# A change to a kernel

A Trainium2 kernel in Tile. Each change is traced through the code before it is run; then its result is given, and at the end why.

## The inputs

From the reference program:

~~~python
D_MODEL = 2048
BATCH = 1
SEQ = 256
DEPTH = 1
HEAD_DIM = 128
SB_HEADS = 6
SB_BLOCK = 128
DIL_GROUPS = ((128, 1), (512, 4), (2048, 16))
DIL_HEADS_PER_GROUP = 2
DIL_HEADS = DIL_HEADS_PER_GROUP * len(DIL_GROUPS)
GLA_HEADS = 4
GLA_DK = 128
GLA_DV = 256
GLA_GATE_RANK = 16
GLA_GATE_TAU = 16.0
GLA_CHUNK = 64
N_BRANCH = 3
D_FF = -(-8 * D_MODEL // (3 * 256)) * 256
N_MOD = 6
EPS = 1e-6
SB_W = SB_HEADS * HEAD_DIM
DIL_W = DIL_HEADS * HEAD_DIM
DIL_OUT_W = DIL_HEADS_PER_GROUP * HEAD_DIM
GLA_QK_W = GLA_HEADS * GLA_DK
GLA_V_W = GLA_HEADS * GLA_DV
IN_SPLITS = (SB_W, SB_W, SB_W, DIL_W, DIL_W, DIL_W, GLA_QK_W, GLA_QK_W, GLA_V_W, GLA_V_W, GLA_GATE_RANK, N_BRANCH * D_MODEL)
IN_WIDTH = sum(IN_SPLITS)
kernel_name = "hybrid_sb_dilated_gla_adaln_block"
_drawn_inputs = setup_inputs
def setup_inputs(seed: int = 0) -> dict:
    key = jax.random.key(seed)
    ks = jax.random.split(key, 20)
    L, D = DEPTH, D_MODEL
    def normal(k, shape, scale):
        return jax.random.normal(k, shape, jnp.float32) * scale
    return {
        "x": normal(ks[0], (BATCH, SEQ, D), 1.0),
        "c": normal(ks[1], (BATCH, D), 1.0),
        "w_ada": normal(ks[2], (L, D, N_MOD * D), 0.5 * D ** -0.5),
        "b_ada": normal(ks[3], (L, N_MOD * D), 0.02),
        "norm1_gain": 1.0 + normal(ks[4], (L, D), 0.02),
        "norm2_gain": 1.0 + normal(ks[5], (L, D), 0.02),
        "w_in": normal(ks[6], (L, D, IN_WIDTH), D ** -0.5),
        "sb_q_gain": 1.0 + normal(ks[7], (L, HEAD_DIM), 0.02),
        "sb_k_gain": 1.0 + normal(ks[8], (L, HEAD_DIM), 0.02),
        "dil_q_gain": 1.0 + normal(ks[9], (L, HEAD_DIM), 0.02),
        "dil_k_gain": 1.0 + normal(ks[10], (L, HEAD_DIM), 0.02),
        "w_gla_a": normal(ks[11], (L, GLA_GATE_RANK, GLA_QK_W), GLA_GATE_RANK ** -0.5),
        "b_gla_a": normal(ks[12], (L, GLA_QK_W), 0.02),
        "gla_out_gain": 1.0 + normal(ks[13], (L, GLA_DV), 0.02),
        "w_br_sb": normal(ks[14], (L, SB_W, D), SB_W ** -0.5),
        "w_br_dil": normal(ks[15], (L, DIL_OUT_W, D), DIL_OUT_W ** -0.5),
        "w_br_gla": normal(ks[16], (L, GLA_V_W, D), GLA_V_W ** -0.5),
        "w_out": normal(ks[17], (L, D, D), D ** -0.5),
        "w_ffn_in": normal(ks[18], (L, D, 2 * D_FF), D ** -0.5),
        "w_ffn_out": normal(ks[19], (L, D_FF, D), D_FF ** -0.5),
    }
def setup_inputs(seed=0):
    import zlib
    import numpy as np
    out = dict(_drawn_inputs(seed))
    spreads = {}
    factors = {'norm1_gain': 8.0,
     'norm2_gain': 8.0,
     'sb_q_gain': 28.673,
     'sb_k_gain': 30.827,
     'dil_q_gain': 8.0,
     'dil_k_gain': 8.0,
     'w_gla_a': 2.965,
     'b_gla_a': 41.957,
     'gla_out_gain': 8.0}
    for name, (base, spread) in spreads.items():
        noise = np.random.default_rng([zlib.crc32(name.encode()), seed]).standard_normal(out[name].shape)
        drawn = base * np.exp(spread * noise) if base else spread * noise
        out[name] = __import__('jax').numpy.asarray(drawn.astype(out[name].dtype))
    for name, factor in factors.items():
        out[name] = (out[name] * factor).astype(out[name].dtype)
    return out
~~~

## The kernel

This version passes the check below. Parts that the changes do not touch are left out, as marked.

~~~python
from contextlib import ExitStack, contextmanager, nullcontext
import numpy as np
import concourse.bass as bass
import concourse.tile as tile
from concourse import mybir
from concourse.masks import make_identity
from concourse._compat import with_exitstack
F32 = mybir.dt.float32
F32R = mybir.dt.float32r
U8 = mybir.dt.uint8
AF = mybir.ActivationFunctionType
ALU = mybir.AluOpType
AX = mybir.AxisListType
P = 128
T = 256
NT = T // P
D = 2048
KC = D // P
DFF = 5632
NB = 512
EPS = 1e-6
COL_A = 7680
COL_G = 7696
N_SB = 6
N_DIL = 6
N_GLA = 4
SEG_SHIFT1, SEG_SCALE1, SEG_GATE1, SEG_SHIFT2, SEG_SCALE2, SEG_GATE2 = range(6)
RATE_IN, RATE_MID, RATE_FFN = 0.8, 0.6, 0.4
DEFER = 4
AHEAD = 4000
WARM = (22, 43, 10, 3)
FIN = 13
GROUPS = ((0, 3), (3, 7), (7, 11), (11, 16))
PIECES = ((0, 3), (3, 4), (7, 4), (11, 2), (13, 3))
GLA_LEVELS = (1, 2, 4, 8, 16, 32, 64)
NFF = 11
RANK = 16
ROW_N1, ROW_N2, ROW_SBQ, ROW_SBK, ROW_DILQ, ROW_DILK, ROW_GB, ROW_GG = 16, 32, 48, 49, 50, 51, 52, 56
def shape_constants():
    i = np.arange(P)
    low = (i[:, None] > i[None, :]).astype(np.float32)
    causal = (i[:, None] < i[None, :]).astype(np.float32)
    t = np.concatenate([np.broadcast_to(i[:, None], (P, P)), np.broadcast_to(i[:, None] + P, (P, 2 * P))], axis=1)
    s = np.broadcast_to(np.concatenate([i, i, i + P])[None, :], (P, 3 * P))
    delta = t - s
    dist = []
    for window, dil in ((128, 1), (512, 4), (2048, 16)):
        ok = (delta >= 0) & (delta % dil == 0) & (delta <= window)
        dist.append(np.where(ok, delta, 1e30).astype(np.float32))
    dist = np.stack(dist, axis=1)
    masks = []
    for lv in GLA_LEVELS:
        seg = (i[:, None] // (2 * lv)) == (i[None, :] // (2 * lv))
        masks.append(seg & ((i[:, None] // lv) % 2 == 0) & ((i[None, :] // lv) % 2 == 1))
    masks.append(i[:, None] == i[None, :])
    masks = np.stack(masks, axis=1).astype(np.float32)
    return {"k_low": low, "k_causal": causal, "k_dist": dist, "k_lvl": masks}
@with_exitstack
def trunk(ctx: ExitStack, tc: tile.TileContext, I, out):
    nc = tc.nc
    const = ctx.enter_context(tc.tile_pool(name="const", bufs=1))
    slot = ctx.enter_context(tc.tile_pool(name="slot", bufs=1))
    wp = ctx.enter_context(tc.tile_pool(name="wp", bufs=4))
    sp = ctx.enter_context(tc.tile_pool(name="sp", bufs=3))
    psa = ctx.enter_context(tc.tile_pool(name="psa", bufs=4, space=bass.MemoryType.PSUM))
    psm = ctx.enter_context(tc.tile_pool(name="psm", bufs=4, space=bass.MemoryType.PSUM))
    far = ctx.enter_context(tc.tile_pool(name="far", bufs=1, space=bass.MemoryType.DRAM))
    uid = [0]
    def nm(base):
        uid[0] += 1
        return f"{base}_{uid[0]}"
    def S(tag, shape, dtype=F32):
        return slot.tile(shape, dtype, tag=tag, name=nm(tag))
    def small(shape, dtype=F32, bufs=8):
        return sp.tile(shape, dtype, tag="tiny", name=nm("tiny"), bufs=bufs)
    def scr(shape, dtype=F32):
        return sp.tile(shape, dtype, tag="scr", name=nm("scr"))
    def acc_bank(shape=None):
        return psa.tile(shape or [P, NB], F32, tag="acc", name=nm("acc"))
    def misc_bank(shape):
        return psm.tile(shape, F32, tag="misc", name=nm("misc"))
    @contextmanager
    def prio(offset=AHEAD):
        with tc.high_priority(offset=offset):
            start = tc.cur_priority
            yield
            n = tc.cur_priority - start
        tc.cur_priority += n
    state = {"rate": 0.0}
    bg = []
    after = []
    later = []
    def tick(n):
        state["due"] = state.get("due", 0.0) + n
        while state["due"] >= 1.0:
            state["due"] -= 1.0
            for work in (bg, after):
                if work and next(work[0], "end") == "end":
                    work.pop(0)
    def flush():
        while bg or after:
            tick(1)
    def load_weights(src, k0, k1, b, w=NB, spare=(), ahead=True, front=()):
        parts = []
        step = (2 * NB) // w
        with prio() if ahead else nullcontext():
            for ka in range(k0, k1, step):
                n = min(step, k1 - ka)
                raw = raw_tile(src, ka, b, n)
                i = len(spare) - (k1 - ka)
                if ka - k0 < len(front):
                    hi, lo = (S(tag, [P, step, w], F32R) for tag in front[ka - k0 : ka - k0 + 2])
                elif i >= 0:
                    hi = S(spare[i], [P, step, w], F32R)
                    lo = S(spare[i + 1], [P, step, w], F32R)
                else:
                    hi, lo = halves_room()
                with tc.issue_after(state["casts_after"]) if "casts_after" in state else nullcontext():
                    halve(hi[:, :n, :], lo[:, :n, :], raw[:, :n, :])
                give_back(raw)
                parts += [(hi[:, i, :], lo[:, i, :]) for i in range(n)]
        return parts
    free_rooms = [f"raw{i}" for i in range(4)]
    lent, kept_back = {}, set()
    def raw_tile(src, ka, b, n=2):
        tag = free_rooms.pop(0)
        raw = S(tag, [P, 2, NB])
        lent[id(raw)] = (tag, raw)
        nc.sync.dma_start(raw[:, :n, :], src[b][:, ka : ka + n, :])
        return raw
    def give_back(raw):
        tag, _ = lent.pop(id(raw))
        if tag in kept_back:
            kept_back.remove(tag)
        else:
            free_rooms.append(tag)
    def more_rooms(*tags):
        free_rooms.extend(tags)
    def fewer_rooms(*tags):
        for tag in tags:
            if tag in free_rooms:
                free_rooms.remove(tag)
            else:
                kept_back.add(tag)
    def halves_room():
        return [wp.tile([P, 2, NB], F32R, tag=tag, name=nm(tag), bufs=4) for tag in ("whi", "wlo")]
    def halve(hi, lo, raw):
        nc.scalar.copy(hi, raw)
        state["split"] = in_order(lo, raw, hi.bitcast(F32), op=ALU.subtract)
    def in_order(*args, **kw):
        with tc.issue_after(state["split"].ins) if "ordered" in state else nullcontext():
            return nc.vector.tensor_tensor(*args, **kw)
    def mm3(ps, lh, ll, rh, rl, start, stop, seeded=False):
        nc.tensor.matmul(ps, lh, rh, start=start, stop=False, skip_group_check=seeded)
        nc.tensor.matmul(ps, lh, rl, start=False, stop=False, skip_group_check=seeded)
        state["mm"] = nc.tensor.matmul(ps, ll, rh, start=False, stop=stop, skip_group_check=seeded)
    def block(pss, act, src, k0, k1, b, base=0, w=None, tiles=range(NT), go_on=False, more=False, seeded=False, steps={}):
        if w is None:
            w = load_weights(src, k0, k1, b)
        for k in range(k0, k1):
            if (k - k0) % 2 == 0 and tiles[-1] == NT - 1:
                tick(state["rate"])
            if k - k0 == DEFER and later:
                with tc.issue_after(state["mm"].ins), prio():
                    later.pop()()
            if k in steps:
                steps[k]()
            wh, wl = w[k - k0]
            for t in tiles:
                h, l = act(base + k, t)
                mm3(pss[t], h, l, wh, wl, k == k0 and not go_on, k == k1 - 1 and not more, seeded)
    def split_from_psum(hi, lo, ps):
        nc.scalar.copy(hi, ps)
        nc.vector.tensor_tensor(lo, ps, hi.bitcast(F32), op=ALU.subtract)
    ident = const.tile([P, P], F32, name="ident")
    make_identity(nc, ident)
    made = next(i for i in reversed(nc.cur_bb.bb.instructions) if i.engine == mybir.EngineType.Pool)
    eps_c = const.tile([P, 3], F32, name="eps_c")
    nc.vector.memset(eps_c[:, 2:3], 1.0)
    ones_r = const.tile([P, P], F32R, name="ones_r")
# ... lines 181 to 187 left out
    def by_chunk(name):
        return I[name].rearrange("o (k p) -> (o k) p", p=P)
    crow = S("H7", [P, P])
    nc.sync.dma_start(crow[0:KC, :], by_chunk("c"))
    c_ps = misc_bank([P, KC])
    c_turn = nc.tensor.transpose(c_ps, crow[:KC, :], ident[:KC, :KC])
    csil = const.tile([P, KC], F32, name="csil")
# ... lines 195 to 200 left out
    rows = S("H6", [P, P])
    brow = S("H5", [P, P])
    vec = const.tile([P, 58], F32, name="vec")
    bada = const.tile([P, 96], F32, name="bada")
    def load_vectors():
        nc.sync.dma_start(rows[16:32, :], by_chunk("norm1_gain"))
        nc.sync.dma_start(brow[0:96, :], by_chunk("b_ada"))
        nc.sync.dma_start(rows[32:48, :], by_chunk("norm2_gain"))
        with tc.issue_after(made):
            for r, name in (
                (ROW_SBQ, "sb_q_gain"),
# ... lines 212 to 219 left out
    def turn_vectors():
        cols_ps = misc_bank([P, 64])
        nc.tensor.transpose(cols_ps[:, :58], rows[:58, :], ident[:58, :58])
        nc.scalar.copy(vec, cols_ps[:, :58])
        bada_ps = misc_bank([P, 96])
        state["row_turn"] = nc.tensor.transpose(bada_ps, brow[:96, :], ident[:96, :96])
        nc.scalar.copy(bada, bada_ps)
    def rsqrt_parts(ss, inv_n, shape):
        v = small(shape)
        nc.vector.tensor_scalar(v, ss, inv_n, EPS, op0=ALU.mult, op1=ALU.add)
        y = small(shape)
        nc.scalar.activation(y, v, AF.Ln)
        nc.scalar.activation(y, y, AF.Exp, scale=-0.5)
        z = small(shape)
        nc.vector.scalar_tensor_tensor(z, y, y, v, op0=ALU.mult, op1=ALU.mult)
        nc.vector.tensor_scalar(z, z, -0.5, 1.5, op0=ALU.mult, op1=ALU.add)
        return y, z
    def rsqrt(ss, inv_n, shape):
        v = small(shape)
        nc.vector.tensor_scalar(v, ss, inv_n, EPS, op0=ALU.mult, op1=ALU.add)
        y = small(shape)
        nc.scalar.activation(y, v, AF.Ln)
        nc.scalar.activation(y, y, AF.Exp, scale=-0.5)
        z = small(shape)
        nc.vector.tensor_mul(z, y, y)
        nc.vector.tensor_mul(z, z, v)
        nc.vector.tensor_scalar(z, z, -0.5, 1.5, op0=ALU.mult, op1=ALU.add)
        nc.vector.tensor_mul(y, y, z)
        return y
    w_ada = I["ada_rest"]
    def ada_mac(acc, raw, k):
        c = csil[:, k : k + 1]
        if k == 0:
            nc.vector.tensor_scalar(acc, raw, c, None, op0=ALU.mult)
        else:
            nc.vector.scalar_tensor_tensor(acc, raw, c, acc, op0=ALU.mult, op1=ALU.add)
    ADA_TAGS = ("T4", "T5", "OS0", "OS1", "OS2", "OD")
    mod1 = const.tile([P, 2, KC], F32, name="mod1")
    def ada_group(k0, k1, tags=ADA_TAGS, between=None):
        n = k1 - k0
        sh, sc = mod1[:, 0, k0:k1], mod1[:, 1, k0:k1]
        count = 0
        pieces = -(-n // 4)
        for i in range(pieces):
            a = k0 + n * i // pieces
            m = k0 + n * (i + 1) // pieces - a
            w = m * P
            acc = S("ada", [P, 2, w])
            for k in range(KC):
                with prio():
                    raw = S(tags[count % len(tags)], [P, 2, w])
                    nc.sync.dma_start(raw, I[f"ada_{a}_{m}"][k])
                    with tc.issue_after(state["macs_after"]) if "macs_after" in state else nullcontext():
                        ada_mac(acc, raw, k)
                count += 1
                if k < KC - 1:
                    yield
            if between is not None:
                between()
            with prio():
                c = slice(a - k0, a - k0 + m)
                sums = small([P, 2, m])
                for j in range(2):
# ... lines 283 to 285 left out
            yield
        gains[GROUPS.index((k0, k1))] = (sh, sc)
    def column_sum(ps, acc):
        return nc.tensor.matmul(ps, acc, ones[:, 0:1], start=True, stop=True)
    def turned_sums(dst, acc, behind=None):
        n = dst.shape[1]
        ps = misc_bank([P, n, P])
        for i in range(n):
            with tc.issue_after(behind) if behind is not None else nullcontext():
                nc.tensor.transpose(ps[:, i, :], acc[:, i * P : (i + 1) * P], ident)
        nc.vector.reduce_sum(dst, ps, axis=AX.X)
    def finish_columns(ps, dst, seg, k0, gain_row=None):
        n = dst.shape[1]
        o = seg * KC + k0
        nc.vector.tensor_tensor(dst, ps, bada[:, o : o + n], op=ALU.add)
        if gain_row is not None:
            g = vec[:, gain_row + k0 : gain_row + k0 + n]
            state["finish"] = nc.vector.scalar_tensor_tensor(dst, dst, 1.0, g, op0=ALU.add, op1=ALU.mult)
    ring = {"tags": ("AR0", "AR1"), "n": 0}
    def araw(shape, dtype=F32):
        ring["n"] += 1
        return S(ring["tags"][ring["n"] % len(ring["tags"])], shape, dtype)
    macs = []
    def mac():
        acc, j, k, raw, done = macs.pop(0)
        with tc.issue_after(state["split"].ins):
            ada_mac(acc[j], raw, k)
        if done is not None:
            after.append(done)
    def ada_segment_steps(acc, seg, done):
        for k in range(KC):
            for j in range(2):
                while len(macs) >= len(ring["tags"]):
                    mac()
                raw = araw([P, 2 * NB])
                c0 = (seg - 2) * D + j * 2 * NB
                with prio():
                    nc.sync.dma_start(raw, w_ada[k * P : (k + 1) * P, c0 : c0 + 2 * NB])
                macs.append((acc, j, k, raw, done if (k, j) == (KC - 1, 1) else None))
                yield
    def last_macs():
        while macs:
            mac()
            yield
    xT = [S(f"T{j}", [P, 4, T]) for j in range(4)]
    xin = [S(f"A{9 + j}", [P, 2, NB]) for j in range(4)]
    def load_x():
        for t in range(NT):
            for hf in range(2):
                nc.sync.dma_start(
                    xin[2 * t + hf].rearrange("p a b -> p (a b)"),
                    I["x"][t * P : (t + 1) * P, hf * 2 * NB : (hf + 1) * 2 * NB],
                )
# ... lines 339 to 367 left out
    def keep_warm(n):
        ps = acc_bank()
        for _ in range(n):
            state["warm"] = nc.tensor.matmul(ps, ones_r, wide, start=True, stop=True)
    wide = S("H2", [P, NB], F32R)
    nc.vector.tensor_copy(wide, ones[:, 0:1].to_broadcast([P, NB]))
    hT = ([S(f"H{j}", [P, 4, T], F32R) for j in range(4)], [S(f"H{4 + j}", [P, 4, T], F32R) for j in range(4)])
    def make_h(k, sh, sc, early=False):
        src = xT[k // 4][:, k % 4, :]
        hf = scr([P, T])
        hi = hT[0][k // 4][:, k % 4, :]
        done = nc.scalar.activation(hi, src, AF.Identity, bias=sh, scale=sc)
        state.setdefault("h_first", done)
        state["h_hi"] = done
        if early:
            nc.vector.tensor_scalar(hf, src, sc, sh, op0=ALU.mult, op1=ALU.add)
        else:
            nc.scalar.activation(hf, src, AF.Identity, bias=sh, scale=sc)
        state["h_lo"] = nc.vector.tensor_tensor(hT[1][k // 4][:, k % 4, :], hf, hi.bitcast(F32), op=ALU.subtract)
    def h_at(k, t):
        c = slice(t * P, (t + 1) * P)
        return hT[0][k // 4][:, k % 4, c], hT[1][k // 4][:, k % 4, c]
    w_in = I["w_in"]
    A = [None] * 13
# ... lines 392 to 394 left out
    LAST = len(GROUPS) - 1
    def proj_block(g, b, w=None, carry=False):
        k0, k1 = GROUPS[g]
        go_on = bool(carried)
        pss = carried.pop() if go_on else [acc_bank() for _ in range(NT)]
        seeded = g == LAST and not go_on
# ... lines 401 to 405 left out
        block(pss, h_at, w_in, k0, k1, b, w=w, go_on=go_on, more=carry, seeded=seeded)
# ... lines 407 to 419 left out
    def h_group(g):
        k0, k1 = GROUPS[g]
        sh, sc = gains[g]
        for k in range(k0, k1):
            make_h(k, sh[:, k - k0 : k - k0 + 1], sc[:, k - k0 : k - k0 + 1], g == 0)
    early = []
    def first_group():
        k0, n = GROUPS[0]
# ... lines 428 to 430 left out
        def load(ks):
            for k in ks:
                raw = S(tags[k % len(tags)], [P, 2, w])
                nc.sync.dma_start(raw, I[f"ada_{k0}_{n}"][k])
                raws.append(raw)
        load(range(0, 3))
        early.extend(load_weights(w_in, 0, 2, orders[0][0], ahead=False))
# ... lines 438 to 455 left out
        def last_mac(q):
            return ada_mac(acc[:, :, chunk(q)], raws[KC - 1][:, :, chunk(q)], KC - 1)
# ... lines 458 to 491 left out
    qg_sb = const.tile([P, 2], F32, name="qgains")
# ... lines 493 to 524 left out
    def head(c, t):
        return A[c // 4][:, t, (c % 4) * P : (c % 4 + 1) * P]
    def head2(c):
        return A[c // 4][:, :, (c % 4) * P : (c % 4 + 1) * P]
    def heads(b):
        return A[b].rearrange("p t (h d) -> p t h d", d=P)
# ... lines 531 to 550 left out
    def qk_turn(parts, behind=None):
        for b, h0, h1, gain in parts:
            for h in range(h0, h1, 2):
                ps = misc_bank([P, NT, 2, P])
                for t in range(NT):
                    for i in range(2):
                        with tc.issue_after(behind) if behind is not None else nullcontext():
                            nc.tensor.transpose(ps[:, t, i, :], heads(b)[:, t, h + i, :], ident)
                nc.scalar.activation(heads(b)[:, :, h : h + 2, :], ps, AF.Copy, scale=gain(h))
# ... lines 560 to 569 left out
        both = causal.unsqueeze(1).to_broadcast([P, 2, P])
        def on_diagonal(x):
            d = x.rearrange("p (b c) -> p b c", c=P)[:, 0:3:2, :]
            nc.vector.tensor_mul(d, d, both)
# ... lines 574 to 626 left out
        for h2 in range(2):
# ... lines 628 to 658 left out
        def at(x, h, t):
            return x[:, h * T + t * P : h * T + (t + 1) * P]
        def scatter_diagonal():
            for t in range(NT):
                ps = misc_bank([P, N_GLA, P])
                for h in range(N_GLA):
                    nc.tensor.matmul(ps[:, h, :], at(kT, h, t), at(qT, h, t), start=True, stop=True)
                nc.vector.copy_predicated(
                    sc_same[:, t * N_GLA : (t + 1) * N_GLA, :],
                    lvl[:, len(GLA_LEVELS), :].unsqueeze(1).to_broadcast([P, N_GLA, P]), ps
                )
# ... lines 670 to 708 left out
        def vh(h, t):
            return A[11 + h // 2][:, t, (h % 2) * T : (h % 2 + 1) * T]
# ... lines 711 to 731 left out
    def dilated():
        qk_turn(dil_parts, state["mm"].ins)
        prob = [S(f"T{j}", [P, 2, W3]) for j in range(3)]
        mx = const.tile([P, NT, N_DIL], F32, name="dmax")
        sm = const.tile([P, NT, N_DIL], F32, name="dsum")
# ... lines 737 to 755 left out
        G = lambda x, g: x[:, :, 2 * g : 2 * g + 2]
# ... lines 757 to 766 left out
    def mixture_rows(prob, sm, lse, den, spans):
        G = lambda x, g: x[:, :, 2 * g : 2 * g + 2]
        coef = const.tile([P, NT, N_DIL], F32, name="dcoef")
        for g in range(3):
            nc.vector.tensor_mul(G(coef, g), G(sm, g), den)
        nc.vector.reciprocal(coef, coef)
        nc.vector.tensor_mul(coef, coef, lse)
        for h in range(N_DIL):
            p = prob[h // 2][:, h % 2, :]
            for t, (a, b) in enumerate(spans):
                nc.vector.tensor_scalar(p[:, a:b], p[:, a:b], coef[:, t, h : h + 1], None, op0=ALU.mult)
# ... lines 778 to 796 left out
    def columns(seg, acc):
        for _ in range(4):
            yield
        v = const.tile([P, KC], F32, name=nm("mod2"))
        for i in range(0, KC, 4):
            turned_sums(v[:, i : i + 4], acc[:, i * P : (i + 4) * P], state["mm"].ins)
            yield
        finish_columns(v, v, seg, 0, ROW_N2 if seg == SEG_SCALE2 else None)
        mod2[seg] = v
    def rows_of(name, seg, acc):
        quarters = [a[:, c : c + NB] for a in acc for c in (0, NB)]
        for j, q in enumerate(quarters):
            br = scr([1, NB])
            nc.sync.dma_start(br, I["b_ada"][:, seg * D + j * NB : seg * D + (j + 1) * NB])
            nc.vector.tensor_add(q[0:1, :], q[0:1, :], br)
            yield
        for _ in range(4):
            yield
        for q in quarters:
            ps = misc_bank([P, NB])
            for c in (slice(0, T), slice(T, NB)):
                hl = S("T6", [P, 2, T], F32R)
                hi, lo = hl[:, 0, :], hl[:, 1, :]
                nc.scalar.copy(hi, q[:, c])
                nc.vector.tensor_tensor(lo, q[:, c], hi.bitcast(F32), op=ALU.subtract)
                yield
                yield
                with tc.issue_after(state["mm"].ins):
                    nc.tensor.matmul(ps[:, c], ones_r, hi, start=True, stop=False)
                    nc.tensor.matmul(ps[:, c], ones_r, lo, start=False, stop=True)
            nc.scalar.copy(q, ps)
            yield
        state[name] = quarters
    def halves(acc):
        return [acc[:, : 2 * NB], acc[:, 2 * NB :]]
    def background():
        for seg in (SEG_SHIFT2, SEG_GATE1, SEG_SCALE2):
            if seg == SEG_GATE1:
                acc = [S(f"T{4 + j}", [P, 2 * NB]) for j in range(2)]
                yield from ada_segment_steps(acc, seg, rows_of("gate1", seg, acc))
            else:
                acc = S("ada", [P, D])
                yield from ada_segment_steps(halves(acc), seg, columns(seg, acc))
        yield from last_macs()
    bg.append(background())
    for b in range(0, 3):
        proj_block(LAST, b)
    qk_norm(sb_parts)
    for b in range(3, 5):
        proj_block(LAST, b)
    state["rate"] = RATE_IN
    proj_block(LAST, 5)
    sb_hi, sb_lo = stick_breaking()
# ... lines 850 to 852 left out
    qk_norm(dil_parts)
    state["rate"] = RATE_MID
    ring["tags"] = ("AR0", "AR1", "KC", "OD")
    rr = []
    groups = []
    for j in range(2):
        pss = [acc_bank() for _ in range(NT)]
        block(pss, h_at, w_in, 0, KC, 13 + j, steps={6: lambda: groups.extend(dilated())} if j else {})
        r = S(f"A{j}", [P, NT, NB])
        with prio():
            for t in range(NT):
                nc.scalar.copy(r[:, t, :], pss[t])
        rr.append(r)
    gtags = (("A2", "A3", "A4"), ("A7", "A8", "T0"))
    gates = {}
    def gate_block(n, br, steps={}):
        pss = [acc_bank() for _ in range(NT)]
        block(pss, h_at, w_in, 0, KC, 15 + 4 * br + n, steps=steps)
        g = S(gtags[n % 2][br], [P, NT, NB])
        with prio():
            for t in range(NT):
                if n == 0:
                    nc.scalar.copy(g[:, t, :], pss[t])
                else:
                    nc.scalar.activation(g[:, t, :], pss[t], AF.Sigmoid)
        gates[n, br] = g
# ... lines 879 to 881 left out
    gate_block(0, 1)
    ring["tags"] = ("AR0", "AR1", "KC", "KD")
    gate_block(0, 2, {2: lambda: od.append(mixture(groups[0]))})
    od = od[0]
    ogT = ([], [])
    for br in range(3):
        with tc.issue_after(state["last_exp"].ins):
            nc.scalar.activation(gates[0, br], gates[0, br], AF.Sigmoid)
    for j in range(2):
        sg = S(f"T{1 + j}", [P, NT, NB])
        with tc.issue_after(state["last_exp"].ins):
            nc.scalar.activation(sg, rr[j], AF.Sigmoid)
        nc.vector.tensor_mul(sg, sg, rr[j])
# ... lines 895 to 898 left out
    for j in range(2):
        hi = S(gtag[0][j], [P, 4, T], F32R)
        lo = S(gtag[1][j], [P, 4, T], F32R)
        for t in range(NT):
# ... lines 903 to 907 left out
            for par in range(2):
                gcol = vec[:, ROW_GG + par : ROW_GG + par + 1]
                src = ps[:, par:4:2, :]
                dh = hi[:, par:4:2, t * P : (t + 1) * P]
                dl = lo[:, par:4:2, t * P : (t + 1) * P]
                nc.scalar.activation(dh, src, AF.Copy, scale=gcol)
                nc.vector.scalar_tensor_tensor(dl, src, gcol, dh.bitcast(F32), op0=ALU.mult, op1=ALU.subtract)
        ogT[0].append(hi)
        ogT[1].append(lo)
    def sb_at(k, t):
        c = slice(t * P, (t + 1) * P)
        return sb_hi[k // 2][:, k % 2, c], sb_lo[k // 2][:, k % 2, c]
    def dil_at(k, t):
        c = slice(t * P, (t + 1) * P)
        return od[:, 0, k, c], od[:, 1, k, c]
    def gla_at(k, t):
        c = slice(t * P, (t + 1) * P)
        return ogT[0][k // 4][:, k % 4, c], ogT[1][k // 4][:, k % 4, c]
    ytags = (("A9", "A10"), ("A0", "A1"), ("T1", "T2"), ("A5", "A6"))
    yT = []
    def transpose_split(src, hi, lo, t):
        ps = misc_bank([P, 4, P])
        for i in range(4):
            nc.tensor.transpose(ps[:, i, :], src[:, i * P : (i + 1) * P], ident)
        c = slice(t * P, (t + 1) * P)
        split_from_psum(hi[:, :, c], lo[:, :, c], ps)
    def y_block(n):
        y = S("T3", [P, NT, NB])
        for br, (src, kc, act) in enumerate(
            ((I["w_br_sb"], 6, sb_at), (I["w_br_dil"], 2, dil_at), (I["w_br_gla"], 8, gla_at))
        ):
            pss = [misc_bank([P, NB]) if br == 1 else acc_bank() for _ in range(NT)]
            block(pss, act, src, 0, kc, n)
            with prio():
                for t in range(NT):
# ... lines 943 to 950 left out
        def turn():
            for t in range(NT):
                transpose_split(y[:, t, :], hi, lo, t)
        later.append(turn)
        yT.append((hi, lo))
    for br in range(3):
        gate_block(1, br)
# ... lines 958 to 966 left out
    def y_at(k, t):
        c = slice(t * P, (t + 1) * P)
        return yT[k // 4][0][:, k % 4, c], yT[k // 4][1][:, k % 4, c]
    while "gate1" not in state:
        tick(1)
    gate1 = state["gate1"]
    x2 = []
    x2ss = const.tile([P, NT, 4], F32, name="x2ss")
    def residual(n, t, ps):
        xr = x2[n][:, t, :]
        tmp = scr([P, NB])
        nc.vector.tensor_mul(tmp, gate1[n], ps)
        nc.vector.tensor_add(xr, xr, tmp)
        junk = scr([P, NB])
        nc.scalar.activation(junk, xr, AF.Square, accum_out=x2ss[:, t, n : n + 1])
        nc.sync.dma_start(x2_far[:, n, t], xr)
    x2_far = far.tile([P, 4, NT, NB], F32, name="x2_far")
    def turn_x2(n, t):
        ps = misc_bank([P, 4, P])
        for i in range(4):
            nc.tensor.transpose(ps[:, i, :], x2[n][:, t, i * P : (i + 1) * P], ident)
        return ps
    def keep_turned(n):
        for t in range(NT):
            nc.scalar.copy(turned[n][:, :, t * P : (t + 1) * P], turn_x2(n, t))
    def norm2_steps(t):
        ss = small([P, 1])
# ... lines 994 to 999 left out
        def turn():
            got["last"] = turn_x2(3, t)
        def norm():
            ps = misc_bank([P, P])
            nc.tensor.matmul(ps, ones, diag, start=True, stop=True)
            rows = scr([P, P])
            nc.scalar.copy(rows, ps)
            for j in range(KC // 4):
                xs, hf = scr([P, 4, P]), scr([P, 4, P])
                src = turned[j][:, :, c] if j < 3 else got["last"]
                nc.vector.tensor_tensor(xs, src, rows.unsqueeze(1).to_broadcast([P, 4, P]), op=ALU.mult)
                for i in range(4):
                    k = 4 * j + i
# ... lines 1013 to 1016 left out
                    else:
                        nc.scalar.activation(
                            hf[:, i, :], xs[:, i, :], AF.Identity, bias=sh2[:, k : k + 1], scale=sc2[:, k : k + 1]
                        )
                hi = h2[0][j][:, :, c]
                nc.scalar.copy(hi, hf)
                nc.vector.tensor_tensor(h2[1][j][:, :, c], hf, hi.bitcast(F32), op=ALU.subtract)
        def set_in(work):
            def step():
                with tc.issue_after(state["mm"].ins), prio(2 * AHEAD):
                    work()
            return step
        return {4: set_in(turn), 9: set_in(norm)}
    h2 = ([S(f"H{j}", [P, 4, T], F32R) for j in range(4)], [S(f"H{4 + j}", [P, 4, T], F32R) for j in range(4)])
    turned = [S(f"A{13 + n}", [P, 4, T]) for n in range(3)]
    for n in range(4):
        xr = S(("A2", "A3", "A4", "A8")[n], [P, NT, NB])
        nc.sync.dma_start(xr, I["x"][:, n * NB : (n + 1) * NB].rearrange("(t p) c -> p t c", p=P))
        x2.append(xr)
    for n in range(3):
        pss = [acc_bank() for _ in range(NT)]
        block(pss, y_at, I["w_out"], 0, KC, n)
        with prio():
            for t in range(NT):
                residual(n, t, pss[t])
        later.append(lambda n=n: keep_turned(n))
    w = load_weights(I["w_out"], 0, KC, 3, spare=("T0", "T3", "OS0", "OS1", "OS2", "OD", "A7", "A11"))
    flush()
    more_rooms("KC")
    sh2, sc2 = mod2[SEG_SHIFT2], mod2[SEG_SCALE2]
    turn_last = later.pop()
    def turn_step():
        with tc.issue_after(state["mm"].ins), prio(2 * AHEAD):
            turn_last()
    steps = {8: turn_step}
    for t in range(NT):
        ps = acc_bank()
        block({t: ps}, y_at, None, 0, KC, 0, w=w, tiles=(t,), steps=steps)
        with prio(3 * AHEAD):
            residual(3, t, ps)
        with prio(2 * AHEAD):
            steps = norm2_steps(t)
    def h2_at(k, t):
        c = slice(t * P, (t + 1) * P)
        return h2[0][k // 4][:, k % 4, c], h2[1][k // 4][:, k % 4, c]
    ftags = ["A0", "A1", "A5", "A6", "A7", "A9", "A10", "A11", "A12", "T0", "T1", "T2", "T3", "T4", "T5",
             "OS0", "OS1", "OS2", "OD", "KD", "H0", "H1"]
    w_ff = I["w_ffn_in"]
    def gate2_bg():
        acc = halves(S("ada", [P, D]))
        yield from ada_segment_steps(acc, SEG_GATE2, rows_of("gate2", SEG_GATE2, acc))
        yield from last_macs()
    state["rate"] = RATE_FFN
    ring["tags"] = ("AR0", "AR1", "KC")
    act = []
    def act_at(k, t):
        c = slice(t * P, (t + 1) * P)
        return act[k // 4][0][:, k % 4, c], act[k // 4][1][:, k % 4, c]
    act_sums = []
    KF = 4 * NFF
    w_fo = I["w_ffn_out"]
    PLACES = [("A13", "A14"), ("A2", "A3")]
    LATE = {8: ("KC", "AR0"), 9: ("AR1", "A15")}
    def left_sums(tags, scratch, xh, xl):
        hi, lo = (S(tag, [P, 4, 2, P], F32R) for tag in tags)
        full, raw = S(scratch[0], [P, 4, T]), S(scratch[1], [P, 4, 2, P])
        nc.vector.tensor_tensor(full, xh.bitcast(F32), xl.bitcast(F32), op=ALU.add)
        (a0, a1), (b0, b1) = ([full[:, c : c + 2, t * P : (t + 1) * P] for t in range(NT)] for c in (0, 2))
        nc.vector.tensor_tensor(raw[:, 0], a1, b1, op=ALU.add)
        nc.vector.tensor_tensor(raw[:, 1], raw[:, 0], a0, op=ALU.subtract)
        nc.vector.tensor_tensor(raw[:, 2], a0, a1, op=ALU.subtract)
        nc.vector.tensor_tensor(raw[:, 3], b0, raw[:, 1], op=ALU.subtract)
        nc.scalar.copy(hi, raw)
        nc.vector.tensor_tensor(lo, raw, hi.bitcast(F32), op=ALU.subtract)
        return hi, lo
    def paired(act, sums, places, src, b0, b1, k1):
        n = len(places)
        p0 = c11, c21 = [acc_bank() for _ in range(NT)]
        def halved(raw):
            hi, lo = halves_room()
            halve(hi, lo, raw)
            return hi, lo
        def differ(x, y, tag=None, into=None):
            d = S(tag, [P, 2, NB]) if into is None else into
            state["split"] = in_order(d, x, y, op=ALU.subtract)
            return d
        def load(c, b):
            return [raw_tile(src, 4 * g + c, b) for g in range(n)]
        def all_back(raws):
            for r in raws:
                give_back(r)
        with prio():
            b11, b12 = load(0, b0), load(0, b1)
            first = [halved(r) for r in b11]
        def times(ps, left, right, g, start=False):
            hi, lo = right
            for i in range(2):
                h, l = left(g, i)
                mm3(ps, h, l, hi[:, i, :], lo[:, i, :], start and i == 0, i == 1, seeded=True)
        def product(ps, left, start=False):
            for g in range(n):
                times(ps, left, first.pop(0), g, start and g == 0)
        total = lambda q: lambda g, i: (sums[g][0][:, q, i, :], sums[g][1][:, q, i, :])
        part = lambda c, t: lambda g, i: act(4 * g + c + i, t)
        product(c11, part(0, 0), True)
        with prio(2 * AHEAD):
            nc.scalar.copy(c21, c11)
        yield
        side, held = misc_bank([P, NB]), scr([P, NB])
# ... lines 1126 to 1128 left out
            first += [halved(t) for t in t1]
            b22 = load(2, b1)
            t2 = [differ(y, t, p[1]) for p, y, t in zip(places, b22, t1)]
            t3 = [differ(y, x, p[0]) for p, x, y in zip(places, b12, b22)]
            all_back(b12)
        product(side, total(0), True)
        with prio(2 * AHEAD):
            nc.scalar.copy(held, side)
        yield
        p1 = c12, c22 = [acc_bank() for _ in range(NT)]
        with prio():
            first += [halved(t) for t in t2]
            b21 = load(2, b0)
            first += [halved(r) for r in b21] + [halved(t) for t in t3]
        rest = []
        for q in range(2 * n):
            g, k = q % n, 4 * n + 2 * q
            if q < n:
                with prio():
                    differ(b21[g], t2[g], into=t2[g])
                    give_back(b21[g])
            w = load_weights(src, k, k + 2, b0)
            with prio():
                rest.append((w, halved(b22[g] if q < n else t2[g])))
                if q < n:
                    give_back(b22[g])
        def add(dst):
            with prio(2 * AHEAD):
                nc.vector.tensor_tensor(dst, c21, held, op=ALU.add)
        product(c21, total(1))
        add(c12)
        product(c11, part(2, 0))
        product(c21, total(2))
        add(c22)
        for q, (w, right) in enumerate(rest):
            k = 4 * n + 2 * q
            block(p0, act, None, k, k + 2, 0, w=w, go_on=True, more=True, seeded=True)
            if q < n:
                times(c12, total(3), right, q)
            else:
                times(c21, part(2, 1), right, q - n)
        block(p0, act, src, 8 * n, k1, b0, go_on=True, seeded=True)
        yield p0, p1
    for i in range(NFF):
        if i == 0:
            pg = [acc_bank() for _ in range(NT)]
            w = load_weights(w_ff, 0, KC, 0, front=("A12", "KD", "AR0", "AR1"), spare=("A9", "A10", "A0", "A1"))
            for t in range(NT):
                block(pg, h2_at, None, 0, KC, 0, w=w, tiles=(t,), steps=steps if t == 0 else {})
            bg.append(gate2_bg())
            pu = [acc_bank() for _ in range(NT)]
        else:
            state["rate"] = (2 if i < 7 else 4) * RATE_FFN
            pg, pu = next(work)
            state["rate"] = 0.0
            if i in LATE:
                assert not macs
                with prio():
                    act_sums.append(left_sums(LATE[i], ("A13", "A14"), *act[i - min(LATE)]))
        sgs = []
        with prio():
            for t in range(NT):
                sg = scr([P, NB])
                nc.scalar.activation(sg, pg[t], AF.Silu)
                sgs.append(sg)
        if i == 0:
            block(pu, h2_at, w_ff, 0, KC - 4, NFF, more=True)
            h2_sums = [left_sums(("A2", "A3"), ("A13", "A14"), h2[0][0], h2[1][0])]
            fewer_rooms("KC")
            more_rooms("A4", "A8")
            state["ordered"] = True
        else:
            block(pu, h2_at, w_ff, 4, KC - 4, NFF + i, go_on=True, more=True, seeded=True)
        if i < NFF - 1:
            work = paired(h2_at, h2_sums, [("A13", "A14")], w_ff, i + 1, NFF + i + 1, KC)
        else:
            work = paired(act_at, act_sums, PLACES, w_fo, 0, 1, KF)
        next(work)
        block(pu, h2_at, w_ff, KC - 4, KC - 2, NFF + i, go_on=True, more=True, seeded=i > 0)
        next(work)
        block(pu, h2_at, w_ff, KC - 2, KC, NFF + i, go_on=True, seeded=i > 0)
        hi = S(ftags[2 * i], [P, 4, T], F32R)
        lo = S(ftags[2 * i + 1], [P, 4, T], F32R)
        with prio():
            for t in range(NT):
                nc.vector.tensor_mul(sgs[t], sgs[t], pu[t])
        def turn(sgs=sgs, hi=hi, lo=lo):
            for t in range(NT):
                transpose_split(sgs[t], hi, lo, t)
        later.append(turn)
        act.append((hi, lo))
    x2 = []
    for n in range(4):
        xr = S(f"H{4 + n}", [P, NT, NB])
        nc.sync.dma_start(xr, x2_far[:, n])
        x2.append(xr)
    LASTK, LASTC = 4, NB // 2
    def add_out(n, t, ps, a=0, end=NB, base=0, store=True):
        tmp = scr([P, end - a])
        nc.vector.tensor_mul(tmp, gate2[n][:, a:end], ps[:, a - base : end - base])
        xr = x2[n][:, t, a:end]
        nc.vector.tensor_add(xr, xr, tmp)
        if store:
            nc.sync.dma_start(out[t * P : (t + 1) * P, n * NB + a : n * NB + end], xr)
    CUT = KF - 14
    K0 = 4 * len(act_sums)
    for n in range(4):
        if n % 2 == 0:
            both = next(work)
        pss = both[n % 2]
        if n == 3:
            fewer_rooms("H2", "H3")
            block(pss, act_at, w_fo, K0, CUT, n, more=True, go_on=True, seeded=True)
            w = load_weights(w_fo, CUT, KF, n, spare=("H2", "H3", "H4", "H5", "A2", "A3"))
            block(pss, act_at, None, CUT, KF, 0, w=w, tiles=(0,), go_on=True, seeded=True)
            with prio():
                add_out(n, 0, pss[0])
            block(pss, act_at, None, CUT, KF - LASTK, 0, w=w, tiles=(1,), go_on=True, more=True, seeded=True)
            side = acc_bank()
            for cols, ps in ((slice(0, NB - LASTC), pss[1][:, : NB - LASTC]), (slice(NB - LASTC, NB), side[:, :LASTC])):
                for k in range(KF - LASTK, KF):
                    wh, wl = w[k - CUT]
                    h, l = act_at(k, 1)
                    mm3(ps, h, l, wh[:, cols], wl[:, cols], k == KF - LASTK and cols.start > 0, k == KF - 1, seeded=True)
                if cols.start == 0:
                    add_out(n, 1, pss[1], end=NB - LASTC)
                    add_out(n, 1, pss[1], NB - LASTC, store=False)
            add_out(n, 1, side, NB - LASTC, base=NB - LASTC)
        else:
            if n == 1:
                block(pss, act_at, w_fo, K0, KF - 10, n, go_on=True, more=True, seeded=True)
                more_rooms("H2", "H3")
                work = paired(act_at, act_sums, PLACES, w_fo, 2, 3, KF)
                next(work)
                block(pss, act_at, w_fo, KF - 10, KF - 6, n, go_on=True, more=True, seeded=True)
                next(work)
                block(pss, act_at, w_fo, KF - 6, KF, n, go_on=True, seeded=True)
            if n == 0:
                flush()
                gate2 = state["gate2"]
                with prio():
                    for t in range(NT):
                        add_out(n, t, pss[t])
                continue
            kept = S("H4", [P, NT, NB])
            with prio():
                for t in range(NT):
                    nc.scalar.copy(kept[:, t, :], pss[t])
            for t in range(NT):
                add_out(n, t, kept[:, t, :])
_INS = ["x", "c", "b_ada", "norm1_gain", "norm2_gain", "sb_q_gain", "sb_k_gain", "dil_q_gain", "dil_k_gain", "w_gla_a",
        "b_gla_a", "gla_out_gain"]
def in_blocks(w, starts):
    k = w.shape[0] // P
    return np.stack([w[:, c : c + NB].reshape(k, P, NB).transpose(1, 0, 2) for c in starts])
def laid_out(w):
    blocks = lambda a: range(0, a.shape[1], NB)
    gates = [COL_G + NB * i for i in range(12)]
    out = {"w_in": in_blocks(w["w_in"], [NB * i for i in range(15)] + gates)}
    out["in_a"] = w["w_in"][:, COL_A : COL_A + RANK].reshape(KC, P, RANK).transpose(1, 0, 2)
    for name in ("w_br_sb", "w_br_dil", "w_br_gla", "w_out", "w_ffn_in", "w_ffn_out"):
        out[name] = in_blocks(w[name], blocks(w[name]))
    ada = w["w_ada"][:, : 2 * D].reshape(KC, P, 2, KC, P)
    for a, m in PIECES:
        out[f"ada_{a}_{m}"] = ada[:, :, :, a : a + m].reshape(KC, P, 2, m * P)
    out["ada_rest"] = w["w_ada"][:, 2 * D :]
    return {name: np.ascontiguousarray(a) for name, a in out.items()}
def kernel(**inputs):
    import concourse.bacc as _bacc
    from concourse.bass_utils import run_bass_kernel_spmd as _run
    nc = _bacc.Bacc("TRN2", target_bir_lowering=False, num_devices=1, dynamic_dma_scratch_size=4096)
    arrays, aps = {}, {}
    for name in _INS:
        a = np.ascontiguousarray(inputs[name])
        if a.ndim == 3:
            a = a.reshape(a.shape[1:])
        arrays[name] = a
    arrays.update(laid_out({n: np.asarray(a).reshape(a.shape[1:]) if np.ndim(a) == 3 else np.asarray(a) for n, a in inputs.items()}))
    arrays.update(shape_constants())
    for name, a in arrays.items():
        aps[name] = nc.dram_tensor(name, a.shape, mybir.dt.from_np(a.dtype), kind="ExternalInput").ap()
    out = nc.dram_tensor("out", (T, D), F32, kind="ExternalOutput").ap()
    with tile.TileContext(nc) as tc:
        trunk(tc, aps, out)
    r = _run(nc, [arrays], core_ids=[0])
    return r.results[0]["out"].reshape(1, T, D)
~~~

## The check

Each version is built for the chip and then run in the instruction-level simulator with its race detector on. The run must end, and the outputs must be finite and agree with the reference within bounds. A version can fail by a data race, a semaphore race, a deadlock, NaN or inf, wrong values, a read of memory that it has not written, or a refusal by the build. The simulator fills memory that was never written with NaN and refuses most reads of bytes that still belong to an earlier tile. Tile gives a tile its slot at its first write; tiles of one tag take their slots in the order in which the code first writes them, while other ready work may be reordered; a deadlock over slots is found when the kernel is built.

## Change 1, to the kernel above

~~~diff
--- before.py
+++ after.py
@@ -25,7 +25,7 @@
 N_DIL = 6
 N_GLA = 4
 SEG_SHIFT1, SEG_SCALE1, SEG_GATE1, SEG_SHIFT2, SEG_SCALE2, SEG_GATE2 = range(6)
-RATE_IN, RATE_MID, RATE_FFN = 0.8, 0.6, 0.4
+RATE_IN, RATE_MID, RATE_OUT, RATE_ROWS = 0.8, 0.6, 0.65, 2.6
 DEFER = 4
 AHEAD = 4000
 WARM = (22, 43, 10, 3)
@@ -1066,8 +1066,7 @@
         acc = halves(S("ada", [P, D]))
         yield from ada_segment_steps(acc, SEG_GATE2, rows_of("gate2", SEG_GATE2, acc))
         yield from last_macs()
-    state["rate"] = RATE_FFN
-    ring["tags"] = ("AR0", "AR1", "KC")
+    state["rate"] = 0.0
     act = []
     def act_at(k, t):
         c = slice(t * P, (t + 1) * P)
@@ -1076,7 +1075,10 @@
     KF = 4 * NFF
     w_fo = I["w_ffn_out"]
     PLACES = [("A13", "A14"), ("A2", "A3")]
-    LATE = {8: ("KC", "AR0"), 9: ("AR1", "A15")}
+    UNIT_PLACES = [("A13", "A14"), ("KC", "A15")]
+    LATE = {9: (("KC", "AR0"), ("AR1", "A15")), 10: (("AR1", "A15"), ("A13", "A14"))}
+    def pairs_of(i):
+        return 2 if i < 9 else 1
     def left_sums(tags, scratch, xh, xl):
         hi, lo = (S(tag, [P, 4, 2, P], F32R) for tag in tags)
         full, raw = S(scratch[0], [P, 4, T]), S(scratch[1], [P, 4, 2, P])
@@ -1163,28 +1165,32 @@
         for q, (w, right) in enumerate(rest):
             k = 4 * n + 2 * q
             block(p0, act, None, k, k + 2, 0, w=w, go_on=True, more=True, seeded=True)
+            if not bg:
+                state["rate"] = RATE_ROWS
             if q < n:
                 times(c12, total(3), right, q)
             else:
                 times(c21, part(2, 1), right, q - n)
-        block(p0, act, src, 8 * n, k1, b0, go_on=True, seeded=True)
+        in_pieces(p0, act, src, 8 * n, k1, b0)
         yield p0, p1
+    def in_pieces(pss, act, src, k0, k1, b, more=False):
+        for k in range(k0, k1, 6):
+            end = min(k + 6, k1)
+            block(pss, act, src, k, end, b, go_on=True, more=more or end < k1, seeded=True)
+            if not bg:
+                state["rate"] = RATE_ROWS
     for i in range(NFF):
         if i == 0:
             pg = [acc_bank() for _ in range(NT)]
             w = load_weights(w_ff, 0, KC, 0, front=("A12", "KD", "AR0", "AR1"), spare=("A9", "A10", "A0", "A1"))
             for t in range(NT):
                 block(pg, h2_at, None, 0, KC, 0, w=w, tiles=(t,), steps=steps if t == 0 else {})
-            bg.append(gate2_bg())
             pu = [acc_bank() for _ in range(NT)]
         else:
-            state["rate"] = (2 if i < 7 else 4) * RATE_FFN
             pg, pu = next(work)
-            state["rate"] = 0.0
             if i in LATE:
-                assert not macs
                 with prio():
-                    act_sums.append(left_sums(LATE[i], ("A13", "A14"), *act[i - min(LATE)]))
+                    act_sums.append(left_sums(*LATE[i], *act[i - min(LATE)]))
         sgs = []
         with prio():
             for t in range(NT):
@@ -1193,14 +1199,17 @@
                 sgs.append(sg)
         if i == 0:
             block(pu, h2_at, w_ff, 0, KC - 4, NFF, more=True)
+            fewer_rooms("KC")
             h2_sums = [left_sums(("A2", "A3"), ("A13", "A14"), h2[0][0], h2[1][0])]
-            fewer_rooms("KC")
-            more_rooms("A4", "A8")
+            h2_sums.append(left_sums(("AR0", "AR1"), ("KC", "A15"), h2[0][1], h2[1][1]))
+            more_rooms("A4", "A8", "OD", "KD")
             state["ordered"] = True
         else:
-            block(pu, h2_at, w_ff, 4, KC - 4, NFF + i, go_on=True, more=True, seeded=True)
+            block(pu, h2_at, w_ff, 4 * pairs_of(i), KC - 4, NFF + i, go_on=True, more=True, seeded=True)
+        if i == 8:
+            fewer_rooms("OD", "KD")
         if i < NFF - 1:
-            work = paired(h2_at, h2_sums, [("A13", "A14")], w_ff, i + 1, NFF + i + 1, KC)
+            work = paired(h2_at, h2_sums, UNIT_PLACES[: pairs_of(i + 1)], w_ff, i + 1, NFF + i + 1, KC)
         else:
             work = paired(act_at, act_sums, PLACES, w_fo, 0, 1, KF)
         next(work)
@@ -1217,11 +1226,15 @@
                 transpose_split(sgs[t], hi, lo, t)
         later.append(turn)
         act.append((hi, lo))
-    x2 = []
-    for n in range(4):
-        xr = S(f"H{4 + n}", [P, NT, NB])
-        nc.sync.dma_start(xr, x2_far[:, n])
-        x2.append(xr)
+    x2, kept = {}, {}
+    def x2_back(n, tag):
+        x2[n] = S(tag, [P, NT, NB])
+        nc.sync.dma_start(x2[n], x2_far[:, n])
+    def keep(n, tag):
+        kept[n] = S(tag, [P, NT, NB])
+        with prio():
+            for t in range(NT):
+                nc.scalar.copy(kept[n][:, t, :], both[n % 2][t])
     LASTK, LASTC = 4, NB // 2
     def add_out(n, t, ps, a=0, end=NB, base=0, store=True):
         tmp = scr([P, end - a])
@@ -1232,14 +1245,24 @@
             nc.sync.dma_start(out[t * P : (t + 1) * P, n * NB + a : n * NB + end], xr)
     CUT = KF - 14
     K0 = 4 * len(act_sums)
+    ring["tags"] = ("H2", "H3", "H5")
+    bg.append(gate2_bg())
+    state["rate"] = RATE_OUT
     for n in range(4):
         if n % 2 == 0:
             both = next(work)
         pss = both[n % 2]
         if n == 3:
-            fewer_rooms("H2", "H3")
-            block(pss, act_at, w_fo, K0, CUT, n, more=True, go_on=True, seeded=True)
-            w = load_weights(w_fo, CUT, KF, n, spare=("H2", "H3", "H4", "H5", "A2", "A3"))
+            in_pieces(pss, act_at, w_fo, K0, CUT, n, more=True)
+            state["rate"] = 0.0
+            flush()
+            gate2 = state["gate2"]
+            for m, tag in ((1, "H2"), (2, "H3"), (3, "H5")):
+                x2_back(m, tag)
+            w = load_weights(w_fo, CUT, KF, n, spare=("A13", "A14", "KC", "AR0", "A2", "A3"))
+            for m in range(n):
+                for t in range(NT):
+                    add_out(m, t, kept[m][:, t, :])
             block(pss, act_at, None, CUT, KF, 0, w=w, tiles=(0,), go_on=True, seeded=True)
             with prio():
                 add_out(n, 0, pss[0])
@@ -1254,28 +1277,18 @@
                     add_out(n, 1, pss[1], end=NB - LASTC)
                     add_out(n, 1, pss[1], NB - LASTC, store=False)
             add_out(n, 1, side, NB - LASTC, base=NB - LASTC)
-        else:
-            if n == 1:
-                block(pss, act_at, w_fo, K0, KF - 10, n, go_on=True, more=True, seeded=True)
-                more_rooms("H2", "H3")
-                work = paired(act_at, act_sums, PLACES, w_fo, 2, 3, KF)
-                next(work)
-                block(pss, act_at, w_fo, KF - 10, KF - 6, n, go_on=True, more=True, seeded=True)
-                next(work)
-                block(pss, act_at, w_fo, KF - 6, KF, n, go_on=True, seeded=True)
-            if n == 0:
-                flush()
-                gate2 = state["gate2"]
-                with prio():
-                    for t in range(NT):
-                        add_out(n, t, pss[t])
-                continue
-            kept = S("H4", [P, NT, NB])
-            with prio():
-                for t in range(NT):
-                    nc.scalar.copy(kept[:, t, :], pss[t])
-            for t in range(NT):
-                add_out(n, t, kept[:, t, :])
+            continue
+        if n == 1:
+            in_pieces(pss, act_at, w_fo, K0, KF - 10, n, more=True)
+            rate, state["rate"] = state["rate"], 0.0
+            work = paired(act_at, act_sums, PLACES, w_fo, 2, 3, KF)
+            next(work)
+            block(pss, act_at, w_fo, KF - 10, KF - 6, n, go_on=True, more=True, seeded=True)
+            next(work)
+            block(pss, act_at, w_fo, KF - 6, KF, n, go_on=True, seeded=True)
+            state["rate"] = rate
+            x2_back(0, "H4")
+        keep(n, ("H6", "H7", "AR1")[n])
 _INS = ["x", "c", "b_ada", "norm1_gain", "norm2_gain", "sb_q_gain", "sb_k_gain", "dil_q_gain", "dil_k_gain", "w_gla_a",
         "b_gla_a", "gla_out_gain"]
 def in_blocks(w, starts):
~~~

### Trace

**Step 1. Hunks in order.**
- Constants: `RATE_FFN` goes; `RATE_OUT` and `RATE_ROWS` come in.
- Before the FFN loop: the rate becomes 0.0, and the ring setting `("AR0","AR1","KC")` is dropped here.
- `UNIT_PLACES`, a new `LATE` and `pairs_of(i)` (2 for i < 9, else 1): touch tags KC, AR0, AR1, A13, A14, A15.
- End of `paired`: the single tail block becomes `in_pieces`, in pieces of 6 k's.
- i == 0: `gate2_bg` is no longer appended here; a second `left_sums` goes into AR0/AR1 with scratch KC/A15; rooms OD and KD are lent.
- i > 0: the `pu` block starts at `4 * pairs_of(i)`; at i == 8 OD and KD are withdrawn; `paired` gets one or two places.
- Output: `x2_back`, `keep`, ring H2/H3/H5; gate2 work moves into the output loop; the additions for n = 0..2 are made at n == 3.

**Step 2. Removed name.** Does anything still read `RATE_FFN`? Its uses at the loop head and in the `else` arm are both deleted in the diff. Nothing printed reads it.

**Step 3. Rooms.** With `fewer_rooms("KC")` and then `more_rooms("A4","A8","OD","KD")`, the list is raw0..raw3, A4, A8, OD, KD, which is 8. A two-place `load` takes 2 tiles at a time. After i == 8 the list has 6, the same count with which the first w_fo product ran before. Three lines of `paired` are left out, so the exact peak is not counted. OD and KD become `ftags[18]` and `ftags[19]`, for i = 9, after their withdrawal at i = 8. That order fits.

**Step 4. Sums and places.** Unit 8 is built at i = 7 with two places, units 9 and 10 with one. At i = 9, `left_sums(("KC","AR0"), ("AR1","A15"), *act[0])` follows unit 8's last use of KC and AR0. At i = 10, A13/A14 serve as scratch after unit 10's product. The tags do not overlap in program order. Whether `act[0]` holds data at that point depends on who has called its `turn`.

**Step 5. Who calls `turn`?** Each i ends with `later.append(turn)`. Within the loop the printed consumer is in `block`: `if k - k0 == DEFER and later:` with DEFER = 4, so a block must span at least five k's. Which blocks do?
- Passing code, unit 1, n = 1: the tail `block(p0, act, src, 8 * n, k1, ...)` runs k = 8..15 and pops at k = 12, before i = 1 makes its own `sg`.
- New code, n = 2: `in_pieces(p0, act, src, 16, 16, b0)` is `range(16, 16, 6)`, with no trip.
- The `rest` blocks: `k, k + 2`, so k - k0 is 0 or 1.
- `block(pu, ..., 4 * pairs_of(i), KC - 4, ...)` at i = 1..8: k = 8..11, so k - k0 is at most 3.
- The `KC - 4, KC - 2` and `KC - 2, KC` blocks: two each.

The products use `times`, which does not go through `block`. So from turn0's append at the end of i = 0 to the end of i = 8 no pop occurs. `later` grows to nine entries, turn0..turn8. The left-out lines of `paired` lie between `side, held = ...` and the `t1` halving; nothing printed there is a second consumer.

**Step 6. First pops.** Unit 9 has n = 1, so its tail has pieces 8..13 and 14..15, and pops at k = 12. `later.pop()` takes the last entry, turn8. turn0 is not traced before unit 9. Then at i = 9 `left_sums` takes `*act[0]`, whose only writer is turn0: a read with no earlier write in program order.

**Step 7. Does the delay reach a slot cycle earlier?** turn0 reads `sgs`, two tiles from `scr(shape)`: tag "scr", pool `sp` with `bufs=3`. Counting first writes from i = 0:
- i = 0: `sg` for t = 0 and t = 1, two slots, held until turn0's transposes.
- Unit 1: `held = scr([P, NB])`, the third slot; free after `add(c22)`.
- i = 1: `sg` for t = 0 can take held's slot; `sg` for t = 1 needs a slot whose holder is one of i = 0's.

So i = 1's second Silu waits for turn0's transposes. Could the scheduler bring turn0 forward? `with tc.issue_after(state["mm"].ins), prio():` places each transpose behind a matmul of unit 9 or later. Priority does not remove that edge.

**Step 8. Closing the cycle.** Must that matmul wait for i = 1? `pg` of unit 1 holds two of the four "acc" banks until both Silus read it, and `pu` the other two until the product with `sgs`. Unit 2's `p0 = c11, c21 = [acc_bank() ...]` and `p1` need those banks. i = 1's second Silu has no slot, so one `pg` bank is not released and its `pu` bank is not either. The later units cannot obtain all four banks, so unit 9's matmul cannot issue. turn0 waits for that matmul, and the Silu waits for turn0. The loop is closed on every schedule.

**Step 9. Missing stop.** For n = 2, the `rest` blocks all have `more=True` and the tail is empty, so p0's last matmul has `stop=False`. Is that a value fault? The Trainium skill's PSUM page says `last_mm` has no observable effect and a synchronised read in the middle of a group is allowed; these matmuls also pass `skip_group_check`. No wrong sum follows.

**Step 10. Output part.** `keep(0,"H6")` and `keep(1,"H7")` free banks before `p1` of the second pair. `keep(2,"AR1")` follows the last use of `act_sums[1]`. `x2_back` fills H4, H2, H3 and H5 before `add_out`. gate2 is taken after `flush()`. H2, H3 and H5 serve the ring after the last h2 read. The operands in `keep` and `x2_back` are scalar copies from PSUM to SBUF and plain DMAs, which are legal. No earlier fault appears here.

**Step 11. Weighing.** Two faults share one cause, blocks of at most four k's that never reach `DEFER`. The slot cycle on "scr" and the PSUM banks arises at i = 1 and would be found when the schedule is built, ahead of any simulated read. The read of unwritten `act[0]` at i = 9 would come only if the build somehow passed. The forecast is a deadlock over slots at build, with the unwritten read as the lesser possibility.

Verdict before the run: it deadlocks (chance of passing: 3 in 100).

### Result

The version deadlocked.

~~~text
DeadlockException: Deadlock detected!
Tile H5_2545_11712 (needed by I-11713, InstDMACopy from kernel.py::323) is waiting for a slot of tag 'H5' of pool 'slot' (bufs=1); all of that tag's slots are held by H5_1489_6957.
Tile H4_2699_12532 (needed by I-12533, InstDMACopy from kernel.py::1232) is waiting for a slot of tag 'H4' of pool 'slot' (bufs=1); all of that tag's slots are held by H4_1488_6956.
Tile H2_2555_11750 (needed by I-11751, InstDMACopy from kernel.py::323) is waiting for a slot of tag 'H2' of pool 'slot' (bufs=1); all of that tag's slots are held by H2_1486_6954.
Tile H3_2544_11674 (needed by I-11675, InstDMACopy from kernel.py::323) is waiting for a slot of tag 'H3' of pool 'slot' (bufs=1); all of that tag's slots are held by H3_1487_6955.
Tile AR1_2382_10978 (needed by I-10980, InstTensorTensor from kernel.py::1085) is waiting for a slot of tag 'AR1' of pool 'slot' (bufs=1); all of that tag's slots are held by AR1_1714_8053.
Tile scr_1786_8357 (needed by I-8358, InstActivation from kernel.py::1198) is waiting for a slot of tag 'scr' of pool 'sp' (bufs=3); all of that tag's slots are held by scr_1689_7929, scr_1690_7931, scr_1785_8355.
Tile A4_1874_8735 (needed by I-8736, InstDMACopy from kernel.py::129) is waiting for a slot of tag 'A4' of pool 'slot' (bufs=1); all of that tag's slots are held by A4_1815_8460.
Tile raw3_1873_8733 (needed by I-8734, InstDMACopy from kernel.py::129) is waiting for a slot of tag 'raw3' of pool 'slot' (bufs=1); all of that tag's slots are held by raw3_1846_8547.
Tile OD_1879_8758 (needed by I-8759, InstDMACopy from kernel.py::129) is waiting for a slot of tag 'OD' of pool 'slot' (bufs=1); all of that tag's slots are held by OD_1851_8557.
Tile raw2_1890_8790 (needed by I-8791, InstDMACopy from kernel.py::129) is waiting for a slot of tag 'raw2' of pool 'slot' (bufs=1); all of that tag's slots are held by raw2_1856_8567.
[cut]
~~~

## Trying a fix

Steps 5, 7 and 8 found this. `scr_1786` at line 1198 is the second Silu of i = 1; `scr_1689` and `scr_1690` are unit 0's pair, awaiting turn0, and `scr_1785` is the first Silu. The repair is one pop inside `rest`, where two-place units still have blocks.

~~~diff
--- before.py
+++ after.py
@@ -1165,4 +1165,7 @@
         for q, (w, right) in enumerate(rest):
             k = 4 * n + 2 * q
+            if 2 * q == DEFER and later:
+                with tc.issue_after(state["mm"].ins), prio():
+                    later.pop()()
             block(p0, act, None, k, k + 2, 0, w=w, go_on=True, more=True, seeded=True)
             if not bg:
~~~

With two places q reaches 2, so each turn is traced before the next unit's Silu and behind a matmul of its own unit. Units 9 and 10 have q up to 1 and still pop at k = 12; turn10 pops in the first w_fo product. `later` never exceeds one entry, and `act[0]` is written before i = 9. The remaining risk is a second fault in the rooms or the background work of the output part, hidden until now. Chance of passing: 74 in 100.

The patched version passed the check.

The run confirms that the cycle is gone, and the check found no fault in the rooms or the background work behind it; the patched version was not run on a chip. The patch cures the fault for the check, whole change kept. The added lines pop in the same form as `block` does: the transposes wait for the last matmul traced before the pop. The forecast's "a matmul of its own unit" is off: turn0's lies in unit 1. Popping just after `add(c22)` would likely serve too.

## Why change 1 failed

Deferred work that holds pool slots must be able to issue before the code that takes those slots again, so not behind a matmul that itself waits on them; `issue_after` is an edge that no priority lifts. The rule comes from the code and the message. Before the change, the one-place unit's tail block of eight k's kept it.

On a chip. The build stops while the instructions are being ordered, so no program exists and nothing reaches a chip.

The trace in hindsight. Steps 5 and 7 decided it.

Step 8 is false in "turn0 waits for that matmul", meaning unit 9's: `later.pop()` takes the newest, so unit 9's tail pops turn8, as step 6 says. Counting the pops on the printed lines, turn0 comes in the third piece (k = 20..25) of n == 1's `in_pieces`. The cycle holds all the same, since that matmul comes later still.

Step 9 is too wide in "p0's last matmul has `stop=False`": that is so for `c11` only. `c21` ends on `times(c21, part(2, 1), right, q - n)`, whose last matmul has its stop. The patched version leaves `c11` as it was and passed, which bears out the step's conclusion for the check.

The result settles the slot doubt. The second fault, `left_sums` reading `act[0]` at i = 9 before turn0, was not run; the patched version pops turn0 in unit 1, so it lacks it. Step 3's room peak rested on left-out lines.

To carry over. When a change widens an unrolled unit or cuts its blocks into pieces, recount whether each unit still has a block long enough to reach the index at which deferred work is issued, and which pool slots that deferred work holds until then.
